# Rescheduling of the layer-0 opening: input rows, squares and first RMS statistic

A Trainium2 kernel in raw Bass, reviewed for correctness before it was run.

## The reference

~~~python
import math
import jax, jax.numpy as jnp
from jax import lax
import numpy as np
D_MODEL = 2048
BATCH = 1
SEQ = 256
DEPTH = 2
HEAD_DIM = 64
EPS = 1e-6
NEG = -1e30
A_WIDTH = D_MODEL // 2
A_BLOCKS = 16
A_BLOCK = A_WIDTH // A_BLOCKS
CONV_WIDTH = 4
RG_C = 8.0
B_HEADS = (D_MODEL // 2) // HEAD_DIM
B_WIDTH = B_HEADS * HEAD_DIM
DILATION_PAIRS = ((128, 1), (512, 4), (2048, 16))
EVEN_IN = 2 * A_WIDTH + 3 * B_WIDTH
EVEN_MIX = A_WIDTH + B_WIDTH
C_HEADS = D_MODEL // (2 * HEAD_DIM)
C_QK = HEAD_DIM
C_V = 2 * HEAD_DIM
ODD_IN = C_HEADS * (4 * C_QK + C_V)
ODD_MIX = C_HEADS * C_V
Q_BLOCK = 128
ROPE_THETA = 500000.0
ROT_DIM = HEAD_DIM // 4
D_FF = -(-8 * D_MODEL // (3 * 256)) * 256
N_EVEN = (DEPTH + 1) // 2
N_ODD = DEPTH // 2
kernel_name = "hybrid_rglru_dilated_diffattn_encoder"
def rms_norm(x, g):
    xf = x.astype(jnp.float32)
    y = xf * lax.rsqrt(jnp.mean(xf * xf, axis=-1, keepdims=True) + EPS)
    return (y * g.astype(jnp.float32)).astype(x.dtype)
def rope_tables(seq):
    pos = jnp.arange(seq, dtype=jnp.float32)
    inv = ROPE_THETA ** (-jnp.arange(0, ROT_DIM, 2, dtype=jnp.float32) / ROT_DIM)
    ang = pos[:, None] * inv[None, :]
    return jnp.cos(ang), jnp.sin(ang)
def apply_partial_rope(x, cos, sin):
    half = ROT_DIM // 2
    shp = (1, x.shape[1]) + (1,) * (x.ndim - 3) + (half,)
    c = cos.reshape(shp)
    s = sin.reshape(shp)
    x1 = x[..., :half].astype(jnp.float32)
    x2 = x[..., half:ROT_DIM].astype(jnp.float32)
    return jnp.concatenate([x1 * c - x2 * s, x2 * c + x1 * s,
                            x[..., ROT_DIM:].astype(jnp.float32)], axis=-1)
def _lin_combine(left, right):
    a_l, b_l = left
    a_r, b_r = right
    return a_l * a_r, a_r * b_l + b_r
def linear_scan(a, u, reverse):
    _, h = lax.associative_scan(_lin_combine, (a, u), reverse=reverse, axis=1)
    return h
def bidirectional_rglru(xc, w_r, b_r, w_i, b_i, lam):
    bsz, seq, _ = xc.shape
    xf = xc.astype(jnp.float32)
    xb = xf.reshape(bsz, seq, A_BLOCKS, A_BLOCK)
    r = jax.nn.sigmoid(jnp.einsum('bsne,dnef->dbsnf', xb, w_r.astype(jnp.float32)).reshape(2, bsz, seq, A_WIDTH)
                       + b_r.astype(jnp.float32)[:, None, None, :])
    i = jax.nn.sigmoid(jnp.einsum('bsne,dnef->dbsnf', xb, w_i.astype(jnp.float32)).reshape(2, bsz, seq, A_WIDTH)
                       + b_i.astype(jnp.float32)[:, None, None, :])
    log_a = -RG_C * r * jax.nn.softplus(-lam.astype(jnp.float32))[:, None, None, :]
    a = jnp.exp(log_a)
    u = jnp.sqrt(jnp.maximum(-jnp.expm1(2.0 * log_a), 0.0)) * (i * xf[None])
    h_fwd = linear_scan(a[0], u[0], reverse=False)
    h_bwd = linear_scan(a[1], u[1], reverse=True)
    return h_fwd + h_bwd
def dilated_branch(q, k, v, window, dilation):
    bsz, seq, nh, dh = q.shape
    half = window // (2 * dilation)
    blk = half
    L = seq // dilation
    nb = -(-L // blk)
    pad = nb * blk - L
    def by_residue(t):
        return t.reshape(bsz, L, dilation, nh, dh).transpose(0, 2, 1, 3, 4)
    def neighbours(t):
        tp = jnp.pad(t, ((0, 0), (0, 0), (blk, pad + blk), (0, 0), (0, 0)))
        tp = tp.reshape(bsz, dilation, nb + 2, blk, nh, dh)
        return jnp.concatenate([tp[:, :, :-2], tp[:, :, 1:-1], tp[:, :, 2:]], axis=3)
    qb = jnp.pad(by_residue(q), ((0, 0), (0, 0), (0, pad), (0, 0), (0, 0)))
    qb = qb.reshape(bsz, dilation, nb, blk, nh, dh)
    kb = neighbours(by_residue(k))
    vb = neighbours(by_residue(v))
    s = jnp.einsum('bdnqhe,bdnkhe->bdnhqk', qb, kb)
    rel = jnp.arange(3 * blk)[None, :] - blk - jnp.arange(blk)[:, None]
    band = jnp.abs(rel) <= half
    key_u = jnp.arange(nb)[:, None] * blk - blk + jnp.arange(3 * blk)[None, :]
    inrange = (key_u >= 0) & (key_u < L)
    valid = band[None, :, :] & inrange[:, None, :]
    s = jnp.where(valid[None, None, :, None, :, :], s, NEG)
    m = jnp.max(s, axis=-1, keepdims=True)
    p = jnp.exp(s - m)
    den = jnp.sum(p, axis=-1, keepdims=True)
    o = jnp.einsum('bdnhqk,bdnkhe->bdnqhe', p, vb) / den.transpose(0, 1, 2, 4, 3, 5)
    lse = (m + jnp.log(den))[..., 0].transpose(0, 1, 2, 4, 3)
    def back(t):
        t = t.reshape((bsz, dilation, nb * blk) + t.shape[4:])[:, :, :L]
        t = jnp.swapaxes(t, 1, 2)
        return t.reshape((bsz, seq) + t.shape[3:])
    return back(o), back(lse)
def dilated_mixture_attention(q, k, v):
    outs, lses = [], []
    for window, dilation in DILATION_PAIRS:
        o, l = dilated_branch(q, k, v, window, dilation)
        outs.append(o)
        lses.append(l)
    wts = jax.nn.softmax(jnp.stack(lses, axis=0), axis=0)
    return jnp.sum(wts[..., None] * jnp.stack(outs, axis=0), axis=0)
def even_mixer(h, w_in, conv_w, conv_b, w_r, b_r, w_i, b_i, lam, w_out, cos, sin):
    bsz, seq, _ = h.shape
    z = h @ w_in
    o1, o2, o3, o4 = A_WIDTH, 2 * A_WIDTH, 2 * A_WIDTH + B_WIDTH, 2 * A_WIDTH + 2 * B_WIDTH
    gate, xr, q, k, v = z[..., :o1], z[..., o1:o2], z[..., o2:o3], z[..., o3:o4], z[..., o4:]
    xc = lax.conv_general_dilated(
        xr, conv_w[:, None, :], window_strides=(1,),
        padding=[(CONV_WIDTH // 2, CONV_WIDTH - 1 - CONV_WIDTH // 2)],
        dimension_numbers=('NWC', 'WIO', 'NWC'), feature_group_count=A_WIDTH) + conv_b
    y_a = bidirectional_rglru(xc, w_r, b_r, w_i, b_i, lam) * jax.nn.gelu(gate.astype(jnp.float32))
    q = apply_partial_rope(q.reshape(bsz, seq, B_HEADS, HEAD_DIM), cos, sin) * (HEAD_DIM ** -0.5)
    k = apply_partial_rope(k.reshape(bsz, seq, B_HEADS, HEAD_DIM), cos, sin)
    v = v.reshape(bsz, seq, B_HEADS, HEAD_DIM).astype(jnp.float32)
    y_b = dilated_mixture_attention(q, k, v).reshape(bsz, seq, B_WIDTH)
    y = jnp.concatenate([y_a, y_b], axis=-1).astype(w_out.dtype)
    return y @ w_out
def diff_attention_mixer(h, w_in, lq1, lk1, lq2, lk2, subln, w_out, lam_init, cos, sin):
    bsz, seq, _ = h.shape
    z = h @ w_in
    qk_w = C_HEADS * 2 * C_QK
    q = z[..., :qk_w].reshape(bsz, seq, C_HEADS, 2, C_QK)
    k = z[..., qk_w:2 * qk_w].reshape(bsz, seq, C_HEADS, 2, C_QK)
    v = z[..., 2 * qk_w:].reshape(bsz, seq, C_HEADS, C_V).astype(jnp.float32)
    q = apply_partial_rope(q, cos, sin) * (C_QK ** -0.5)
    k = apply_partial_rope(k, cos, sin)
    f32 = jnp.float32
    lam = (jnp.exp(jnp.sum(lq1.astype(f32) * lk1.astype(f32)))
           - jnp.exp(jnp.sum(lq2.astype(f32) * lk2.astype(f32))) + lam_init)
    nq = seq // Q_BLOCK
    qb = jnp.swapaxes(q.reshape(bsz, nq, Q_BLOCK, C_HEADS, 2, C_QK), 0, 1)
    def block(qblk):
        s = jnp.einsum('bqhje,bkhje->bhjqk', qblk, k)
        p = jax.nn.softmax(s, axis=-1)
        att = p[:, :, 0] - lam * p[:, :, 1]
        return jnp.einsum('bhqk,bkhe->bqhe', att, v)
    o = jnp.swapaxes(lax.map(block, qb), 0, 1).reshape(bsz, seq, C_HEADS, C_V)
    o = rms_norm(o, subln) * (1.0 - lam_init)
    return o.reshape(bsz, seq, ODD_MIX).astype(w_out.dtype) @ w_out
def swiglu(h, w_gate, w_up, w_down):
    return (jax.nn.silu(h @ w_gate) * (h @ w_up)) @ w_down
def setup_inputs(seed: int = 0) -> dict:
    key = jax.random.key(seed)
    ks = iter(jax.random.split(key, 40))
    def nrm(shape, scale):
        return jax.random.normal(next(ks), shape, jnp.float32) * scale
    def gain(shape):
        return 1.0 + nrm(shape, 0.02)
    x = nrm((BATCH, SEQ, D_MODEL), 1.0)
    norm_mix_pre = gain((DEPTH, D_MODEL))
    norm_mix_post = gain((DEPTH, D_MODEL))
    norm_ffn_pre = gain((DEPTH, D_MODEL))
    norm_ffn_post = gain((DEPTH, D_MODEL))
    ev_w_in = nrm((N_EVEN, D_MODEL, EVEN_IN), D_MODEL ** -0.5)
    ev_conv_w = nrm((N_EVEN, CONV_WIDTH, A_WIDTH), CONV_WIDTH ** -0.5)
    ev_conv_b = nrm((N_EVEN, A_WIDTH), 0.02)
    ev_w_r = nrm((N_EVEN, 2, A_BLOCKS, A_BLOCK, A_BLOCK), A_BLOCK ** -0.5)
    ev_b_r = nrm((N_EVEN, 2, A_WIDTH), 0.02)
    ev_w_i = nrm((N_EVEN, 2, A_BLOCKS, A_BLOCK, A_BLOCK), A_BLOCK ** -0.5)
    ev_b_i = nrm((N_EVEN, 2, A_WIDTH), 0.02)
    a_c = jax.random.uniform(next(ks), (N_EVEN, 2, A_WIDTH), jnp.float32, 0.9, 0.999)
    base = a_c ** (1.0 / RG_C)
    ev_lam = jnp.log(base) - jnp.log1p(-base)
    ev_w_out = nrm((N_EVEN, EVEN_MIX, D_MODEL), EVEN_MIX ** -0.5)
    od_w_in = nrm((N_ODD, D_MODEL, ODD_IN), D_MODEL ** -0.5)
    od_lam_q1 = nrm((N_ODD, C_QK), 0.1)
    od_lam_k1 = nrm((N_ODD, C_QK), 0.1)
    od_lam_q2 = nrm((N_ODD, C_QK), 0.1)
    od_lam_k2 = nrm((N_ODD, C_QK), 0.1)
    od_subln = gain((N_ODD, C_V))
    od_w_out = nrm((N_ODD, ODD_MIX, D_MODEL), ODD_MIX ** -0.5)
    ffn_w_gate = nrm((DEPTH, D_MODEL, D_FF), D_MODEL ** -0.5)
    ffn_w_up = nrm((DEPTH, D_MODEL, D_FF), D_MODEL ** -0.5)
    ffn_w_down = nrm((DEPTH, D_FF, D_MODEL), D_FF ** -0.5)
    return {"x": x, "norm_mix_pre": norm_mix_pre, "norm_mix_post": norm_mix_post,
            "norm_ffn_pre": norm_ffn_pre, "norm_ffn_post": norm_ffn_post,
            "ev_w_in": ev_w_in, "ev_conv_w": ev_conv_w, "ev_conv_b": ev_conv_b,
            "ev_w_r": ev_w_r, "ev_b_r": ev_b_r, "ev_w_i": ev_w_i, "ev_b_i": ev_b_i,
            "ev_lam": ev_lam, "ev_w_out": ev_w_out,
            "od_w_in": od_w_in, "od_lam_q1": od_lam_q1, "od_lam_k1": od_lam_k1,
            "od_lam_q2": od_lam_q2, "od_lam_k2": od_lam_k2, "od_subln": od_subln,
            "od_w_out": od_w_out,
            "ffn_w_gate": ffn_w_gate, "ffn_w_up": ffn_w_up, "ffn_w_down": ffn_w_down}
def reference(x, norm_mix_pre, norm_mix_post, norm_ffn_pre, norm_ffn_post,
              ev_w_in, ev_conv_w, ev_conv_b, ev_w_r, ev_b_r, ev_w_i, ev_b_i, ev_lam, ev_w_out,
              od_w_in, od_lam_q1, od_lam_k1, od_lam_q2, od_lam_k2, od_subln, od_w_out,
              ffn_w_gate, ffn_w_up, ffn_w_down):
    seq = x.shape[1]
    cos, sin = rope_tables(seq)
    for layer in range(DEPTH):
        h = rms_norm(x, norm_mix_pre[layer])
        j = layer // 2
        if layer % 2 == 0:
            m = even_mixer(h, ev_w_in[j], ev_conv_w[j], ev_conv_b[j], ev_w_r[j], ev_b_r[j],
                           ev_w_i[j], ev_b_i[j], ev_lam[j], ev_w_out[j], cos, sin)
        else:
            lam_init = 0.8 - 0.6 * math.exp(-0.3 * layer)
            m = diff_attention_mixer(h, od_w_in[j], od_lam_q1[j], od_lam_k1[j], od_lam_q2[j],
                                     od_lam_k2[j], od_subln[j], od_w_out[j], lam_init, cos, sin)
        x = x + rms_norm(m.astype(x.dtype), norm_mix_post[layer])
        h = rms_norm(x, norm_ffn_pre[layer])
        f = swiglu(h, ffn_w_gate[layer], ffn_w_up[layer], ffn_w_down[layer])
        x = x + rms_norm(f.astype(x.dtype), norm_ffn_post[layer])
    return x
_drawn_inputs = setup_inputs
def setup_inputs(seed=0):
    import zlib
    import numpy as np
    out = dict(_drawn_inputs(seed))
    spreads = {}
    factors = {'norm_ffn_post': 3.466,
     'ev_b_r': 8.0,
     'ev_b_i': 8.0,
     'od_lam_k2': 3.777,
     'od_subln': 40.896,
     'od_lam_k1': 3.431}
    for name, (base, spread) in spreads.items():
        noise = np.random.default_rng([zlib.crc32(name.encode()), seed]).standard_normal(out[name].shape)
        drawn = base * np.exp(spread * noise) if base else spread * noise
        out[name] = __import__('jax').numpy.asarray(drawn.astype(out[name].dtype))
    for name, factor in factors.items():
        out[name] = (out[name] * factor).astype(out[name].dtype)
    return out
~~~

## The kernel before

This version passed the check below.

Parts that the change does not touch are left out, as marked.

~~~python
import math
from contextlib import ExitStack
import numpy as np
import concourse.bass as bass
from concourse import mybir
F32 = mybir.dt.float32
F32R = mybir.dt.float32r
BF16 = mybir.dt.bfloat16
ALU = mybir.AluOpType
ACT = mybir.ActivationFunctionType
AX = mybir.AxisListType
P = 128
T = 256
NT = T // P
D = 2048
KC = 512
KT = KC // P
NC = D // KC
EPS = 1e-6
NEG = -1e30
HD = 64
SCALE = HD ** -0.5
ROT = HD // 4
AW = D // 2
AT = AW // P
CONV = 4
DFF = -(-8 * D // (3 * 256)) * 256
NF = DFF // KC
CV = 2 * HD
LAM_INIT = 0.8 - 0.6 * math.exp(-0.3)
SCRATCH = 1024
RAW, HI, LO = 3, 4, 3
BLOCK_RAW = 8
POST_GAIN = 5
SPILLED = 6
HI_LEAD, LO_LEAD = 3, 2
PAR_SLOT = 8
RG_FIRST = 8
WARM_UP = 5
TILE_UNITS = 3
RG_X = 6
KEYS_SLOT = ((20, 31), (6, 12))
XP = T + CONV - 1
PAR = 3 * 2 * AT + (CONV + 1) * AT
C_LAM, C_BR, C_BI, C_CW, C_CB = 0, 2 * AT, 4 * AT, 6 * AT, 6 * AT + CONV * AT
HEADS_OF_GROUP = 8
SERIES = 9
class Task:
    def __init__(self, kind, b=0, layer=None, slot=None, passes=(0, 3), src=None, what=None, g=0, t=0, c=0, i=0,
# ... lines 50 to 56 left out
        self.rope = 0
        self.hi = self.e = self.m = self.stat = self.sq = self.update = self.gained = None
        self.prev_pt = self.tok_free = self.stage_free = None
class Slot:
    def __init__(self, u, kg, n, first, last, w, cb=0, region="h", layer=0):
# ... lines 62 to 64 left out
        self.adds, self.starts = w in ("ev_out", "od_out", "down"), w != "down" and kg == 0
        self.pre, self.early, self.mid, self.post = [], [], [], []
        self.b = self.block_e = self.block_m = None
ENTRIES = ("P1B", "P1A", "d0", "P5A", "d1", "P5B", "P6A", "P6B", "P3B",
           "P7A", "P7B", "P3A", "P2A", "d3", "P4A", "P2B", "P4B", "d2")
FIRST_ENTRIES = ("P1B", "P1A", "d0", "P5A", "d1", "P5B", "d3", "P6A", "P6B", "P3B",
                 "P7A", "P7B", "P3A", "P2A", "P4A", "P2B", "P4B", "d2")
DOWNS = ("d0", "d1", "d3", "d2")
LOADS = ("d0", "g2", "u2", "g0", "u1", "u0", "d1", "u3", "g1", "g3", "d3", "d2")
FIRST_LOADS = ("d0", "g2", "u2", "g0", "u0", "d1", "u1", "u3", "d3", "g1", "g3", "d2")
EARLY = FIRST_LOADS[:4]
FORMS = ("P5A", "P6A", "P6B", "P4B")
TRANSFERS = ("P5B", "P7A", "P7B", "P4A")
PAIRS = {"A": (0, 1), "B": (2, 3)}
LEFT = ("S1A", "S1B", "S2A", "S4A", "S2B", "S4B", "S3A", "S3B")
TOTALS = ("S1A", "S3A", "S2A", "S4A", "S1B", "S3B", "S2B", "S4B")
HEAD_LEFT = LEFT[:1]
LEFT_OF = {"P5": "S1", "P6": "S2", "P7": "S3", "P3": "S4"}
BANKS = 3
# ... lines 84 to 88 left out
                 "P2": ("g", second), "P3": ("u", second)}[name[:2]]
    return f"{column}{k}"
def addend_of(name):
    first, second = PAIRS[name[2]]
    return {"P5": f"u{first}", "P6": f"u{second}", "P4": f"g{second}", "P7": f"u{second}"}[name[:2]]
class Body:
    def __init__(self, layer, j, index, u, e, m, n_head):
        self.layer, self.j, self.index, self.first = layer, j, index, j == 0
        self.base, self.e, self.m = u, e, m
        self.u = {name: u + i for i, name in enumerate(FIRST_ENTRIES if j == 0 else ENTRIES)}
        self.head_gate, self.head_up, self.next, self.prev = n_head, n_head + 1, None, None
        self.form = {name: len(FORMS) * index + i + 1 for i, name in enumerate(FORMS)}
    def last(self, product):
        return max(self.u[product + "A"], self.u[product + "B"])
    def down_half(self, j, t):
        h = 2 * len(DOWNS) * self.index + 2 * DOWNS.index(f"d{j}") + t
        return h % BANKS, h // BANKS
def drains(index, k):
    return (2 * len(DOWNS) * (index + 1) + BANKS - 1 - k) // BANKS
def loads_of(body):
    return FIRST_LOADS[len(EARLY):] if body.first else LOADS
class Part:
    def __init__(self, layer=0, tasks=None, bodies=None, tail=None):
        self.layer, self.tasks, self.bodies, self.tail = layer, tasks, bodies, tail
class Tail:
    def __init__(self, e, m):
        self.e, self.m = e, m
def ahead(u, lead):
    return u + 1 + min(lead, 1 + max(u, 0) // 2)
class Plan:
    def __init__(self):
        self.u = self.n = self.e = self.m = self.heads = self.ropes = 0
        self.stats = self.squares = self.updates = self.xm = 0
        self.y_gains, self.y_counts = {"pool": 0, "dve": 0}, {}
        self.source = {}
        self.ready, self.read, self.pt, self.parts = {}, {}, {}, []
        self.stat, self.update, self.squared, self.y_gained = {}, {}, {}, {}
        self.bodies = self.scores = self.products = 0
        self.place, self.after, self.heads_of, self.head_units, self.x_read, self.wholes, self.last_body = {}, {}, [], [], [], {}, []
        self.last_ups = []
    def slot(self, w, kg, n, first, last, **where):
        self.u += 1
        return Slot(self.u - 1, kg, n, first, last, w, **where)
def mixer_slots(plan, layer):
    slots, evacs, b = [], {}, 2 * layer
    def unit(w, kg, cb, region, first, last):
        slots.append(plan.slot(w, kg, plan.n, first, last, cb=cb, region=region, layer=layer))
        plan.n += last
    if layer == 0:
        order = ([("xr", g, 2 + g) for g in range(2)] + [("gate", g, g) for g in range(2)]
                 + [(w, g, 4 + 2 * i + g) for g in range(2) for i, w in enumerate("qkv")])
        groups, w_in, w_out = 2, "ev_in", "ev_out"
    else:
        columns = {"q": 0, "k": 4, "v": 8}
        order = [(w, g, columns[w] + g) for g in range(4) for w in ("qkv" if g else "qvk")]
        groups, w_in, w_out = 4, "od_in", "od_out"
    def put(slot, front=False, **what):
        task = Task(layer=layer, b=b, **what)
        slots[slot].post.insert(0, task) if front else slots[slot].post.append(task)
        return task
    for kg in range(NC):
        for i, (_, _, cb) in enumerate(order[:2]):
            slots.append(plan.slot(w_in, kg, plan.n + i, kg == 0, kg == NC - 1, cb=cb, region="h", layer=layer))
    plan.n += 2
    for i, (what, g, cb) in enumerate(order):
        if i < 2:
            s = len(slots) - 2 + i
        else:
            for kg in range(NC):
                unit(w_in, kg, cb, "h", kg == 0, kg == NC - 1)
            s = len(slots) - 1
        head_free = plan.heads + HEADS_OF_GROUP * (g - 1) if g >= 2 else 0
        evacs[what, g] = put(s, kind="evac", what=what, g=g, n=slots[s].n, u=slots[s].u, s=s, head_free=head_free)
        if what in ("q", "k"):
            evacs[what, g].rope = plan.ropes
            plan.ropes += NT
    n_in = len(slots)
    for kg in range(NC):
        for cb in range(NC):
            unit(w_out, kg, cb, "y", True, True)
    for (what, g), evac in evacs.items():
        if what != "v":
            for t in range(NT):
                if (what, g) == ("xr", 0):
                    slots[evac.s + 1].mid.append(Task("T", b, layer, src=what, g=g, t=t, evac=evac))
                else:
                    put(evac.s + 1 + (what in ("q", "k")), kind="T", src=what, g=g, t=t, evac=evac)
    starts = [evacs["v", g].s + 1 + 2 * (layer == 0 and g == 0) for g in range(groups)]
    if layer == 1:
        starts[0] = evacs["k", 0].s + 3
    for s in range(len(slots)):
        for kind, lag in (("s0", 0), ("pt", 1), ("pv", 2), ("s", 0)):
            for g, start in enumerate(starts):
                i = s - start - lag
                if 0 <= i < HEADS_OF_GROUP:
                    n = plan.heads + HEADS_OF_GROUP * g + i
                    if kind == "pv" and layer == 0:
                        slots[s].early.insert(0, Task(kind, b, layer, g=g, i=i, n=n, v_group=evacs["v", g].n))
                        continue
                    task = put(s, kind=kind, g=g, i=i, n=n, v_group=evacs["v", g].n)
                    if kind == "pt" and layer == 1:
                        slots[s].early.append(Task("difference", n=task.n))
    for g, start in enumerate(starts):
        kg = g + 2 if layer == 0 else g
        last_head = plan.heads + HEADS_OF_GROUP * (g + 1) - 1
        if layer == 1:
            put(start + HEADS_OF_GROUP + 1, kind="heads", g=g)
            slots[start + HEADS_OF_GROUP + 2].early.append(Task("heads_scale", g=g))
        for t in range(NT):
            s = n_in if kg == 2 else start + HEADS_OF_GROUP + 2
            if layer == 1 and g < groups - 1:
                s += 1
            task = Task("T", b, layer, src="tok", g=kg, t=t, head=last_head)
            slots[s].post.insert(t if kg == 2 else len(slots[s].post), task)
    plan.heads += HEADS_OF_GROUP * groups
    if layer == 0:
        slot_of = [(12, 17, 21, 25)[i // 2] + 2 * (i % 2) for i in range(AT)]
        for i, s in enumerate(slot_of):
            put(RG_FIRST + i, kind="rg_conv", i=i)
            put(s, kind="rg_gates", i=i)
            slots[s + 1].mid.append(Task("rg_decay", b, layer, i=i))
            if i % 2 == 0:
                for j in range(2):
                    put(s + 3, kind="rg_root", i=i + j)
            put(s + 3 - i % 2, kind="rg_scan", i=i)
            if i + 2 < AT:
                put(s + RAW + 1, kind="gate_weights", i=i + 2)
        for i, s in enumerate(slot_of):
            put(s + 4 - i % 2, front=i < AT - 1, kind="rg_out", i=i)
        for i in range(2):
            put(PAR_SLOT + 2, kind="gate_weights", i=i)
        for i in range(4):
            put(PAR_SLOT + i, kind="par", i=i)
    for i, s in enumerate(KEYS_SLOT[layer]):
        put(s, kind="zero_keys", i=i)
    put(len(slots) - 12, kind="gains")
    slots[-12].post[-1].b = b + 1
    return slots
def half(slot, t, after_high=(), after_low=()):
    if not after_high and not after_low:
        return [Task("half", slot=slot, t=t)]
    high, low, rest = (Task("half", slot=slot, t=t, passes=(j, j + 1)) for j in range(3))
    return [high, *after_high, low, *after_low, rest]
def hi(u):
    return Task("hi", u=u)
def lo(u):
    return Task("lo", u=u)
def add_output(slot, t):
    return [Task("add_output", slot=slot, t=t)] if slot.adds else []
def run(slots):
    tasks = []
    for s in slots:
        tasks += s.pre + half(s, 0) + s.early
        tasks += [hi(u) for u in range(max(TILE_UNITS, ahead(s.u - 1, HI_LEAD)), ahead(s.u, HI_LEAD))]
        tasks += [lo(u) for u in range(max(TILE_UNITS, ahead(s.u - 1, LO_LEAD)), ahead(s.u, LO_LEAD))]
        tasks += add_output(s, 0) + s.mid + half(s, 1) + add_output(s, 1) + s.post
    return tasks
def head_end(slots, body):
    def left(name):
        return Task("sums", 2 * body.layer + 1, body.layer, what=name)
    def total(name):
        return Task("left_total", 2 * body.layer + 1, body.layer, what=name)
    def high_ahead(before, s):
        return [hi(u) for u in range(ahead(before, HI_LEAD), ahead(s.u, HI_LEAD))]
    def low_ahead(before, s):
        return [lo(u) for u in range(ahead(before, LO_LEAD), ahead(s.u, LO_LEAD))]
    gate, up = slots
    tasks = half(gate, 0) + [total(TOTALS[2])]
    tasks += high_ahead(gate.u - 1, gate) + low_ahead(gate.u - 1, gate) + [left(name) for name in HEAD_LEFT]
    tasks += half(gate, 1) + gate.post + half(up, 0) + [Task("early_load", src=body, what=name) for name in EARLY[2:]] + [total(TOTALS[3]), Task("spill", 2 * body.layer + 1, slot=up)]
    tasks += high_ahead(gate.u, up) + half(up, 1) + low_ahead(gate.u, up) + up.post
    return tasks
def boundary_tasks(b):
    return (lambda c, t: Task("update", b, c=c, t=t), lambda c, t: Task("T", b, src="x", g=c, t=t),
            lambda c, t: Task("square", b, c=c, t=t))
def first_boundary(slots):
    square = boundary_tasks(0)[2]
    for c, s in ((2, 3), (3, 4)):
        slots[s].early += [Task("input_T", c=c), Task("input_lo", c=c)]
    slots[7].early.append(Task("load_parameters"))
    slots[4].early += [square(c, t) for c in range(2) for t in range(NT)]
    slots[5].early += [Task("input", c=c) for c in range(NC)]
    slots[5].early.append(Task("rms_x", 0))
    tile_units = [Task("tile_unit", slot=slot, u=slot.u) for slot in slots[:TILE_UNITS]]
    tasks = [task for task in run(slots) if not (task.kind == "half" and task.slot.u < TILE_UNITS)]
    def place(kind, u):
        return next(i for i, task in enumerate(tasks) if task.kind == kind and task.u == u)
    last_squares = place("hi", 7)
    tasks[last_squares:last_squares] = [square(c, t) for c in range(2, NC) for t in range(NT)]
    tasks.insert(place("evac", 6), tasks.pop(place("hi", 9)))
    tile_units.insert(2, Task("input_T", c=1))
    return tile_units + tasks
def y_tasks(b):
    return (lambda slot, t: Task("add_output", slot=slot, t=t), lambda slot, t: Task("y_square", b, slot=slot, t=t),
            lambda t: Task("rms_y", b, t=t), lambda c, t, engine="pool": Task("y_gain", b, c=c, t=t, what=engine))
def boundary(b, before, after):
    update, turn, square = boundary_tasks(b)
    add, y_square, rms_y, y_gain = y_tasks(b)
    s0, s1, s2, s3 = before
    a0, a1, a2, a3, a4, a5 = after
    u = s0.u
    tasks = half(s0, 0, [hi(u + 3)]) + half(s0, 1) + half(s1, 0, [lo(u + 2)], [hi(u + 4), add(s0, 1)])
    tasks += half(s1, 1, [], [lo(u + 3)]) + [add(s1, 0), y_square(s1, 0), hi(u + 5), add(s0, 0)] + half(s2, 0)
    tasks += [y_gain(1, 0, "dve"), lo(u + 4), add(s2, 0)] + half(s3, 0, [y_square(s0, 0)], [y_gain(0, 0, "dve")])
    tasks += [y_square(s2, 0), add(s3, 0), y_square(s3, 0), y_gain(2, 0), rms_y(0)] + half(s2, 1, [], [add(s1, 1)])
    tasks += [y_square(s0, 1), update(0, 0), add(s2, 1), hi(u + 6), lo(u + 5)]
    tasks += half(s3, 1, [turn(0, 0), y_square(s1, 1)])
    tasks += [add(s3, 1), update(1, 0), y_gain(0, 1, "dve"), y_gain(1, 1), y_square(s2, 1), y_square(s3, 1), rms_y(1), update(0, 1)]
    tasks += half(a0, 0) + [lo(u + 6), turn(1, 0)] + half(a1, 0, [], [turn(0, 1), y_gain(3, 1, "dve")])
    tasks += half(a2, 0) + [update(1, 1), hi(u + 7)] + half(a0, 1)
    tasks += [update(2, 0), square(2, 0), hi(u + 8), y_gain(3, 0, "dve"), lo(u + 7), square(0, 1), update(3, 0), y_gain(2, 1, "dve"), update(2, 1), turn(2, 0), square(1, 0)]
    tasks += half(a1, 1) + half(a3, 0, [turn(1, 1)]) + [hi(u + 9), turn(2, 1), square(1, 1), update(3, 1)]
    tasks += half(a2, 1) + half(a3, 1, [hi(u + 10)]) + [lo(u + 8), turn(3, 0), lo(u + 9)] + half(a4, 0)
    tasks += [hi(u + 11), lo(u + 10), turn(3, 1), lo(u + 11)]
    if b % 2:
        tasks += [Task("left_total", b, b // 2, what=name) for name in TOTALS[:2]]
    tasks += [square(0, 0), hi(u + 12)] + half(a4, 1)
    tasks += half(a5, 0, [], [square(2, 1)]) + [square(3, 1)] + half(a5, 1) + [square(3, 0), Task("rms_x", b)]
    return tasks
def last_boundary(b, before):
    update, turn, square = boundary_tasks(b)
    add, y_square, rms_y, y_gain = y_tasks(b)
    s0, s1, s2, s3 = before
    u = s0.u
    tasks = half(s0, 0) + [hi(u + 3), lo(u + 2)] + half(s1, 0) + [add(s0, 0), y_square(s0, 0), y_gain(0, 0)]
    tasks += half(s2, 0) + [add(s1, 0), y_square(s1, 0), y_gain(1, 0)] + half(s0, 1)
    tasks += [add(s2, 0), y_square(s2, 0), y_gain(2, 0), lo(u + 3), add(s0, 1), y_square(s0, 1), y_gain(0, 1)]
    tasks += half(s1, 1) + [add(s1, 1), y_square(s1, 1), y_gain(1, 1)] + half(s3, 0) + half(s2, 1)
    tasks += [add(s3, 0), y_square(s3, 0), rms_y(0), y_gain(3, 0, "dve"), add(s2, 1), y_square(s2, 1)]
    tasks += [update(0, 0), update(1, 0), Task("store", c=0, n=2, t=0), update(2, 0), update(3, 0), Task("store", c=2, n=2, t=0)]
    tasks += half(s3, 1) + [add(s3, 1), y_square(s3, 1), y_gain(2, 1, "dve"), rms_y(1), y_gain(3, 1, "dve")]
    tasks += [update(0, 1), update(1, 1), Task("store", c=0, n=2, t=1), update(2, 1), Task("store", c=2, n=1, t=1)]
    tasks += [update(3, 1), Task("store", c=3, n=1, t=1)]
    return tasks
def with_early_loads(tasks, body):
    ready = max(i for i, task in enumerate(tasks)
                if task.kind == "y_gain" and task.what == "pool" or task.kind == "T" and task.g == 1 and task.t == 1)
    early = [Task("early_load", src=body, what=name) for name in EARLY[:2]]
    return tasks[:ready + 1] + early + tasks[ready + 1:]
def number(plan, tasks):
    for task in tasks:
        if task.kind == "T":
            task.e = plan.e
            plan.e += 1
            if task.src != "x":
                plan.read["tok" if task.src == "tok" else "stage", task.t] = task.e
            key = {"x": ("x", task.b), "tok": ("y", task.layer)}.get(task.src, (task.src, task.layer))
            plan.ready[(*key, task.g, task.t)] = task.e
            plan.source[(*key, task.g, task.t)] = task
            if task.src == "tok":
                task.m = plan.m
                plan.m += 1
            if task.src == "x":
                task.m = plan.xm
                task.update = plan.update.get((task.b, task.g, task.t))
                plan.xm += KT
        elif task.kind == "s0":
            task.m = plan.products
            plan.scores += 1
        elif task.kind == "pv":
            task.m = plan.scores
            plan.products += 1
        elif task.kind == "pt":
            task.e = plan.e
            plan.e += 1
            plan.pt[task.n] = task.e
        elif task.kind in ("rms_x", "rms_y"):
            task.stat, task.sq = plan.stats, plan.squares
            plan.stat[task.kind, task.b, task.t] = plan.stats
            plan.stats += 1
        elif task.kind in ("square", "y_square"):
            task.sq, task.update = plan.squares, plan.update.get((task.b, task.c, task.t))
            task.stat = plan.stat.get(("rms_x", task.b - 1, 0))
            plan.squares += 1
            if task.kind == "y_square":
                plan.squared[task.b, task.slot.cb, task.t] = plan.squares
        elif task.kind == "y_gain":
            task.sq, task.gained = plan.squared[task.b, task.c, task.t], plan.y_gains[task.what]
            plan.y_gained[task.b, task.c, task.t] = task.what, plan.y_gains[task.what]
            plan.y_gains[task.what] += 1
            plan.y_counts[task.b] = dict(plan.y_gains)
        if task.kind in ("evac", "silu"):
            task.stat = plan.stat["rms_x", task.b, 0]
        if task.kind == "update":
            if task.b:
                task.stat, task.update = plan.stat["rms_y", task.b, task.t], plan.updates
                task.m = plan.y_gained[task.b, task.c, task.t]
                plan.update[task.b, task.c, task.t] = plan.updates
                plan.updates += 1
        if task.kind in ("evac", "update", "pv", "s", "silu", "gate_up"):
            task.tok_free = [plan.read.get(("tok", t)) for t in range(NT)]
            task.stage_free = [plan.read.get(("stage", t)) for t in range(NT)]
        if task.kind == "s":
            task.prev_pt = plan.pt.get(task.n - 1)
        if task.kind == "half" and not task.slot.recurrent:
            region, kg = task.slot.lhs
            key = ("x", task.slot.b) if region == "h" else ("y", task.slot.layer)
            if region == "h" and task.slot.b == 0:
                task.m, task.hi = KT * (kg + 1), "xT"
            elif task.slot.w == "down":
                task.e, task.m = task.slot.block_e + task.t, task.slot.block_m + task.t
            else:
                turn = plan.source[(*key, kg, task.t)]
                task.e, task.m, task.hi = turn.e, turn.m, turn.src
def gains_after(tasks, slot, b):
    i = next(i for i, task in enumerate(tasks) if task.kind == "half" and task.slot is slot and task.t == 0)
    tasks[i + 1:i + 1] = [Task("gains", b), Task("reload", b)]
def make_plan():
    plan, before = Plan(), None
    for layer in range(2):
        slots = mixer_slots(plan, layer)
        plan.heads_of.append(plan.heads)
        n_gate, n_up = plan.n, plan.n + 1
        head = [plan.slot(w, kg, n, kg == 0, kg == NC - 1, layer=layer)
                for kg in range(NC) for w, n in (("gate", n_gate), ("up", n_up))]
        for b, part in ((2 * layer, slots), (2 * layer + 1, head)):
            for slot in part:
                slot.b = b
        head[-2].post.append(Task("silu", 2 * layer + 1, n=n_gate, u=head[-2].u))
        head[-1].post.append(Task("gate_up", n=n_gate, u=head[-1].u))
        bodies = [Body(layer, j, plan.bodies + j, plan.u + len(ENTRIES) * j, 0, 0, n_gate)
                  for j in range(NF - 1)]
        for body, after in zip(bodies, bodies[1:]):
            body.next, after.prev = after, body
        plan.head_units.append([slot.u for slot in head])
        plan.last_ups.append(head[-1].u)
        plan.bodies += NF - 1
        plan.last_body.append(plan.bodies - 1)
        plan.u += len(ENTRIES) * (NF - 1)
        plan.n += 2 + NC
        n_start = 2 * NC - 2 if before else 2 * NC
        start = boundary(2 * layer, before, slots[:n_start]) if before else first_boundary(slots[:n_start])
        tasks = (start + run(slots[n_start:-NC]) + with_early_loads(boundary(2 * layer + 1, slots[-NC:], head[:-2]), bodies[0]) + head_end(head[-2:], bodies[0]))
        if before:
            gains_after(tasks, before[2], 2 * layer)
        number(plan, tasks)
        b = 2 * layer + 1
        turns = [task for task in tasks if task.kind == "T" and task.src == "x" and task.b == b]
        plan.x_read.append((max(task.sq for task in tasks if task.kind == "square" and task.b == b) + 1,
                            max(task.e for task in turns) + 1))
        for task in turns:
            if task.g >= 2:
                plan.wholes[task.e] = len(plan.wholes) + 1
        plan.parts.append(Part(layer, tasks=tasks))
        for j in range(NF - 1):
            body = bodies[j]
            body.e, body.m = plan.e, plan.m
            plan.e += NT
            plan.m += NT
        plan.parts.append(Part(layer, bodies=bodies, tail=Tail(plan.e, plan.m)))
        assert plan.e % 2 == 0 and plan.n % 2 == 0
        plan.e += NT
        plan.m += NT
        for t in range(NT):
            plan.read["tok", t] = plan.e - NT + t
        before = [plan.slot("down", 0, plan.n - NC + cb, True, True, cb=cb, region="y", layer=layer) for cb in range(NC)]
        for slot in before:
            slot.block_e, slot.block_m = plan.e - NT, plan.m - NT
    tasks = last_boundary(4, before)
    gains_after(tasks, before[2], 4)
    number(plan, tasks)
    plan.parts.append(Part(tasks=tasks))
    place_loads(plan)
    return plan
class Place:
    def __init__(self, buf, count, free):
        self.buf, self.count, self.free = buf, count, free
def place_loads(plan):
    count, free = [0] * BLOCK_RAW, [()] * BLOCK_RAW
    def take(key, buffers, released):
        buf = min(buffers, key=lambda i: max((when for _, _, when in free[i]), default=-1))
        count[buf] += 1
        plan.place[key] = Place(buf, count[buf], [wait[:2] for wait in free[buf]])
        free[buf] = released
    def released(body, name):
# ... lines 464 to 475 left out
    for part in plan.parts:
# ... lines 477 to 483 left out
        for body in part.bodies or ():
            for name in loads_of(body):
                take((body.index, name), range(BLOCK_RAW), released(body, name))
            for name in ENTRIES:
                plan.place[body.u[name]] = plan.place[body.index, weight_of(name)]
        if part.bodies:
            for buf in (POST_GAIN, SPILLED, SPILLED + 1):
                plan.after[part.layer, buf] = [wait[:2] for wait in free[buf]]
def trunk(nc, x, norm_mix_pre, norm_mix_post, norm_ffn_pre, norm_ffn_post,
# ... lines 493 to 500 left out
    with ExitStack() as ctx:
        def sb(name, shape, dt=F32):
            return ctx.enter_context(nc.sbuf_tensor(name, shape, dt))
        def sem(name):
            return ctx.enter_context(nc.semaphore(name))
# ... lines 506 to 516 left out
        with ExitStack() as attention:
            vb = [attention.enter_context(nc.sbuf_tensor(f"vb{i}", [P, NT, KC], F32)) for i in range(2)]
            kz = attention.enter_context(nc.sbuf_tensor("kz", [P, KT, 2, T], F32))
# ... lines 520 to 575 left out
        acc = [[ctx.enter_context(nc.psum_tensor(f"acc{i}{t}", [P, KC], F32)) for t in range(NT)] for i in range(2)]
        tp = [ctx.enter_context(nc.psum_tensor(f"tp{i}", [P, KT, P], F32)) for i in range(2)]
        heads = ctx.enter_context(nc.psum_tensor("heads", [P, 4, T], F32))
# ... lines 579 to 582 left out
        x0_in = [sem(f"x0_in{k}") for k in range(KT)]
        xT_in = [None] + [sem(f"xT_in{c}") for c in range(1, NC)]
        x0_hi = sem("x0_hi")
        xT_hi = sem("xT_hi")
# ... lines 587 to 596 left out
        t_hi = sem("t_hi")
        x_in = [sem(f"x_in{c}") for c in range(NC)]
        ident_in = sem("ident_in")
        par_in = sem("par_in")
# ... lines 601 to 666 left out
        RG_ACT, RG_DECAY, RG_SCAN, RG_OUT = 8, 2, 5, 2
        PREP = 25
# ... lines 669 to 680 left out
        def transfer_done(eng, body, name):
            eng.wait_ge(transferred[name], 16 * (body.index + 1))
        def operand(lhs, hi, k, t):
            region, kg = lhs
            if region == "y" and kg < 2:
                src = y_hi if hi else y_lo
            else:
                src, kg = (h_hi if hi else h_lo), kg - 2 * (region == "y")
            return src[:, kg * KT + k, t * P:(t + 1) * P]
        def region_of(task):
# ... lines 691 to 699 left out
        def _(sp):
# ... lines 701 to 715 left out
            def spill(b, slot):
                place = plan.place[slot.u]
                sp.wait_ge(landed[place.buf], 16 * place.count)
                sp.wait_ge(upd_done, 1 + max(plan.update[b, c, t] for c in range(NC) for t in range(NT)))
                for t in range(NT):
                    sp.dma_start(out_rows[:, t, :], xs[:, t, :]).then_inc(spilled[t], 16)
# ... lines 722 to 725 left out
            def load(key, src):
                place = plan.place[key]
                wait_free(place.free)
                sp.dma_start(raw[place.buf][:, :, :], src.rearrange("(k p) n -> p k n", p=P)).then_inc(landed[place.buf], 16)
            def input_chunk(c):
                cols = slice(c * KC, (c + 1) * KC)
# ... lines 732 to 783 left out
            def task_of(task):
# ... lines 785 to 794 left out
                elif task.kind == "reload":
                    reload(task.b)
                elif task.kind == "input":
                    input_chunk(task.c)
                    if task.c == 0:
# ... lines 800 to 825 left out
        def _(act):
# ... lines 827 to 838 left out
            def chunk_hi(c):
                act.wait_ge(xT_in[c], 16)
                for kt in range(c * KT, (c + 1) * KT):
                    tile_hi(kt)
            def hi(u, body=None, name=None):
                place = plan.place[u]
                if name in TRANSFERS:
                    transfer_done(act, body, name)
                elif name in FORMS:
                    act.wait_ge(form_done, body.form[name])
                else:
                    act.wait_ge(landed[place.buf], 16 * place.count)
                if u >= HI:
                    act.wait_ge(unit_done, u - HI + 1)
                act.activation(w_hi[u % HI][:, :, :], raw[place.buf][:, :, :], ACT.Copy).then_inc(hi_done, 1)
            def square(task):
                if task.sq:
                    act.wait_ge(sq_done, task.sq)
# ... lines 857 to 997 left out
            def task_of(task):
                if task.kind == "T":
                    transposed(task)
                elif task.kind in ("square", "y_square"):
                    square(task)
                elif task.kind == "hi":
                    hi(task.u)
                elif task.kind == "sums":
                    left_high(task.what, task.layer)
# ... lines 1007 to 1043 left out
            def high(body, name):
                hi(body.u[name], body, name)
            def copy(body, name):
                act.wait_ge(unit_done, body.last(name) + 1)
# ... lines 1048 to 1082 left out
            def block(body):
                def high_next(name):
                    u = body.base + len(ENTRIES) + ENTRIES.index(name)
                    if body.next:
                        hi(u, body.next, name)
                    else:
                        hi(u)
                unload(body.prev, 2, 0)
                seed(body, 0, 1)
# ... lines 1092 to 1190 left out
        def _(pe):
# ... lines 1192 to 1254 left out
            def task_of(task):
                if task.kind == "half":
# ... lines 1257 to 1263 left out
                    if slot.recurrent:
                        pe.wait_ge(rg_out, RG_OUT * KT * (slot.kg + 1))
                        product(slot.u, slot.n, slot.lhs, slot.first, slot.last, task.t, task.passes)
                        return
                    if task.hi == "xT":
                        product(slot.u, slot.n, slot.lhs, slot.first, slot.last, task.t, task.passes, high=(xT_hi, task.m - 1),
                                low=(xT_lo, task.m))
                        return
                    high = (x_hi, task.m + KT) if task.hi == "x" else (t_hi, task.m + 1)
                    product(slot.u, slot.n, slot.lhs, slot.first, slot.last, task.t, task.passes, high=high,
                            low=(tp_free[task.e % 2], task.e // 2 + 1))
# ... lines 1275 to 1495 left out
        def _(dve):
# ... lines 1497 to 1514 left out
            def lo(u):
                dve.wait_ge(hi_done, u + 1)
                if u >= LO:
                    dve.wait_ge(unit_done, u - LO + 1)
                dve.tensor_tensor(w_lo[u % LO][:, :, :], raw[plan.place[u].buf][:, :, :],
                                  w_hi[u % HI][:, :, :].bitcast(F32), ALU.subtract).then_inc(lo_done, 1)
            def form(body, name):
                place = plan.place[body.index, addend_of(name)]
                dve.wait_ge(landed[place.buf], 16 * place.count)
                total = raw[plan.place[body.index, weight_of(name)].buf][:, :, :]
                if name[:2] == "P7":
                    place_first = plan.place[body.index, weight_of(name)]
                    dve.wait_ge(landed[place_first.buf], 16 * place_first.count)
                    if "P5" + name[2] in TRANSFERS:
                        transfer_done(dve, body, "P5" + name[2])
                dve.tensor_tensor(total, total, raw[place.buf][:, :, :], ALU.add).then_inc(form_done, 1)
            def operand_lo(e, m, hi_ap, lo_ap):
                dve.wait_ge(t_hi, m + 1)
                dve.tensor_tensor(lo_ap, tp[e % 2][:, :, :], hi_ap.bitcast(F32), ALU.subtract).then_inc(tp_free[e % 2], 1)
            def left_total(name, layer):
# ... lines 1535 to 1544 left out
                if pair == "A":
                    if name == "S1A":
                        dve.wait_ge(pv_done, plan.heads_of[layer])
                        whole(s1, second, 1)
                        whole(s3, first, 1)
                        dve.wait_ge(left_part, NC * layer + 2)
                    elif name == "S3A":
                        whole(s2, first, 0)
                        dve.wait_ge(left_part, NC * layer + 3)
                    elif name == "S4A":
                        whole(s4, second, 0)
                        dve.wait_ge(left_part, NC * layer + 4)
                elif name == "S1B":
                    dve.wait_ge(whole_done, 8 * (layer + 1))
# ... lines 1559 to 1905 left out
        def _(pool):
# ... lines 1907 to 1992 left out
            def transfer(body, name):
                total, part = plan.place[body.index, weight_of(name)], plan.place[body.index, addend_of(name)]
                pair = name[2]
                if name[:2] == "P7":
# ... lines 1997 to 2024 left out
_INS = ["x", "norm_mix_pre", "norm_mix_post", "norm_ffn_pre", "norm_ffn_post", "ev_w_in", "ev_conv_w", "ev_conv_b",
        "ev_w_r", "ev_b_r", "ev_w_i", "ev_b_i", "ev_lam", "ev_w_out", "od_w_in", "od_lam_q1", "od_lam_k1",
        "od_lam_q2", "od_lam_k2", "od_subln", "od_w_out", "ffn_w_gate", "ffn_w_up", "ffn_w_down"]
def kernel(**inputs):
# ... lines 2029 to 2038 left out
    args = [nc.dram_tensor(f"in_{n}", a.shape, mybir.dt.from_np(a.dtype), kind="ExternalInput").ap()
            for n, a in arrays.items()]
    args.append(nc.dram_tensor("out_0", arrays["x"].shape, F32, kind="ExternalOutput").ap())
# ... lines 2042 to 2045 left out
~~~

## The change

The opening of layer 0 competes for DMA and ScalarE time with the first weight units. The change moves the load of the row-layout input one slot later. The squares that feed the first RMS statistic move with it, so that the high parts of units 6 and 7 are made first. The statistic is still placed ahead of the first evacuation, at unit 6.

~~~diff
--- before.py
+++ after.py
@@ -265,16 +265,16 @@
     square = boundary_tasks(0)[2]
     for c, s in ((2, 3), (3, 4)):
         slots[s].early += [Task("input_T", c=c), Task("input_lo", c=c)]
     slots[7].early.append(Task("load_parameters"))
-    slots[4].early += [square(c, t) for c in range(2) for t in range(NT)]
-    slots[5].early += [Task("input", c=c) for c in range(NC)]
+    slots[5].early += [square(c, t) for c in range(2) for t in range(NT)]
+    slots[6].early += [Task("input", c=c) for c in range(NC)]
     slots[5].early.append(Task("rms_x", 0))
     tile_units = [Task("tile_unit", slot=slot, u=slot.u) for slot in slots[:TILE_UNITS]]
     tasks = [task for task in run(slots) if not (task.kind == "half" and task.slot.u < TILE_UNITS)]
     def place(kind, u):
         return next(i for i, task in enumerate(tasks) if task.kind == kind and task.u == u)
-    last_squares = place("hi", 7)
+    last_squares = place("hi", 8)
     tasks[last_squares:last_squares] = [square(c, t) for c in range(2, NC) for t in range(NT)]
     tasks.insert(place("evac", 6), tasks.pop(place("hi", 9)))
     tile_units.insert(2, Task("input_T", c=1))
     return tile_units + tasks
~~~

## The check

The check is the build for the chip, then a run in the instruction-level simulator with its race detector on. The run must end, and the outputs must be finite and agree with the reference within bounds. The ways it can end:

A. it passes
B. a data race: two accesses to the same memory (SBUF, PSUM or DRAM) that nothing orders, a PSUM bank conflict among them
C. a semaphore race: a wait that different increments can meet, or an increment or clear that is not ordered with a wait and can change what the wait sees
D. deadlock or hang: instructions wait on each other for ever, whether the build finds the cycle, the simulator stops, or the run times out
E. NaN or inf turns up in an output or on the way
F. wrong values: finite, but they differ from the reference by more than the check allows
G. a read of memory that was never written or still holds another tile's data, or an access out of bounds
H. the build refuses the kernel: no space, an operand or instruction that the hardware rules do not allow, or a check of the builder such as low-precision accumulation
I. the chip stops the program with an error

## The review, before the run

Only task order changes. The semaphore targets are derived from that order by `number`, so the review rebuilds the list.

**Where the high parts fall.** With `HI_LEAD` 3, `ahead(3)` is 6, `ahead(4)` is 8 and `ahead(5)` is 9. Slot 4 therefore emits hi 6 and hi 7, and slot 5 emits hi 8. In `run`, `s.early` comes before the hi tasks of the same slot.

**Old order.**
- Slot 4: four squares (c = 0, 1), hi 6, four squares (c = 2, 3), hi 7.
- Slot 5: inputs, `rms_x`, hi 8.
- `rms_x` follows all eight squares, and `task.stat, task.sq = plan.stats, plan.squares` gives it `sq` = 8.

**New order.**
- Slot 4: hi 6, hi 7.
- Slot 5 early: four squares (c = 0, 1), then `slots[5].early.append(Task("rms_x", 0))`.
- `last_squares = place("hi", 8)` then inserts the squares of c = 2, 3 directly before hi 8. That point is after everything in slot 5's `early`, so it is after `rms_x`.
- `number` walks this list and gives `rms_x` `sq` = 4. The squares of chunks 2 and 3 get 4 to 7.

This is the least trusted place. The statistic needs the sums of squares of all 2048 columns, that is four chunks by two row tiles. Its wait now covers only chunks 0 and 1.

**Does anything else order the late squares against the statistic?** `square` waits for `sq_done` at its own number, which orders ScalarE against its own earlier squares only. The guard against overwriting sums still in use is `plan.stat.get(("rms_x", task.b - 1, 0))`. For b = 0 that key is absent, so it yields None.

The body of `rms_x` is not shown. If it runs on VectorE, as seems likely, it is released at `sq_done` = 4. The same value releases ScalarE's square of (2, 0), so the read of the chunk 2 and 3 partial sums and the writes of them have no order in either direction.

If those sums are read first, they have never been written and the simulator holds NaN there. That NaN would reach the scale used by `evac` and then the output. If `rms_x` had a ScalarE stage that waited for the reduction, the late squares would be ordered after the read. The fault would then appear as an uninitialised read or a NaN instead of a race.

**Deadlock.** The squares need the rows that SP loads in slot 6. Lines of the SP stream are hidden, so this is not fully closed. ScalarE finishes hi 6 and hi 7 before the squares, and VectorE finishes lo 6 (slot 4) before `rms_x`. A weight load up to unit 9, reusing three buffers, would need only lo 6. A wait on lo 7 would close a cycle, but nothing shown asks for that so early.

**Checked and found safe.**
- `sq_done` has one producer, and the eight squares keep consecutive numbers in ScalarE order. Later boundaries still count from 8.
- `plan.stat["rms_x", 0, 0]` exists before the `evac` of unit 6 is numbered, so no key is missing.
- Moving hi 9 next to `place("evac", 6)` is unaffected, since hi 9 is still emitted in slot 6.
- The `input_T` and `input_lo` tasks of chunks 2 and 3 stay in slots 3 and 4, so the PE waits on `xT_hi` and `xT_lo` are the same.
- The order of hi and lo tasks is unchanged, so the `hi_done`, `lo_done` and `unit_done` counts keep their meaning.
- No shape, dtype, allocation or PSUM bank changes.

The expected first report is the race on the per-chunk sums, between the statistic's read and the squares of chunks 2 and 3. A NaN check that fires when the reduction executes could come ahead of it.

Chances: A 3%, B 53%, C 2%, D 7%, E 17%, F 4%, G 13%, H 1%, I 0%.

Forecast: B.

## The result

The version read memory that it had not written, or went out of bounds.

~~~text
RuntimeError: Attempt to read data for sbuf tensor small (id: 43) accessed memory that's partially uninitialized
~~~

## The repair

A later version passed the same check. Against the failing version:

~~~diff
--- before.py
+++ after.py
@@ -262,19 +262,19 @@
     return (lambda c, t: Task("update", b, c=c, t=t), lambda c, t: Task("T", b, src="x", g=c, t=t),
             lambda c, t: Task("square", b, c=c, t=t))
 def first_boundary(slots):
     square = boundary_tasks(0)[2]
     for c, s in ((2, 3), (3, 4)):
         slots[s].early += [Task("input_T", c=c), Task("input_lo", c=c)]
     slots[7].early.append(Task("load_parameters"))
     slots[5].early += [square(c, t) for c in range(2) for t in range(NT)]
     slots[6].early += [Task("input", c=c) for c in range(NC)]
-    slots[5].early.append(Task("rms_x", 0))
+    slots[6].early.append(Task("rms_x", 0))
     tile_units = [Task("tile_unit", slot=slot, u=slot.u) for slot in slots[:TILE_UNITS]]
     tasks = [task for task in run(slots) if not (task.kind == "half" and task.slot.u < TILE_UNITS)]
     def place(kind, u):
         return next(i for i, task in enumerate(tasks) if task.kind == kind and task.u == u)
     last_squares = place("hi", 8)
     tasks[last_squares:last_squares] = [square(c, t) for c in range(2, NC) for t in range(NT)]
     tasks.insert(place("evac", 6), tasks.pop(place("hi", 9)))
     tile_units.insert(2, Task("input_T", c=1))
     return tile_units + tasks
~~~

## Why

**The cause.** `first_boundary` places the squares, the inputs and `rms_x` by two methods. Most go into a slot's `early` list by slot number. The squares of chunks 2 and 3 are spliced in later, at the position of a named high part: `last_squares = place("hi", 8)`. The failing version moved the splice point from `hi 7` to `hi 8` but left `slots[5].early.append(Task("rms_x", 0))` in slot 5.

**Where the splice lands.** `ahead(3)` is 6, `ahead(4)` is 8 and `ahead(5)` is 9, so slot 4 emits hi 6 and hi 7, and slot 5 emits hi 8. `run` puts `s.early` ahead of the high parts of the same slot. The relevant tasks of slot 5 are therefore:

1. four squares, chunks 0 and 1
2. `rms_x`
3. four squares, chunks 2 and 3
4. hi 8

In the passing version the late squares sat before hi 7, still in slot 4, and `rms_x` followed in slot 5.

**From list order to wait.** `number` sets `task.stat, task.sq = plan.stats, plan.squares` when it meets the statistic, and raises `plan.squares` by one per square. In the passing order `rms_x` gets 8. In the failing order it gets 4, and the squares of chunks 2 and 3 are numbered 4 to 7 after it. A wait built from that value is satisfied when half of the eight sums exist.

This is boundary 0, the first use of these sums. The statistic then reads sums for four chunks by two row tiles, up to half of them not yet written. That fits the message: `small` is "partially uninitialized", not wholly so.

**The repair.** Its one changed line is `slots[6].early.append(Task("rms_x", 0))`. The splice stays before hi 8 in slot 5, so all eight squares now precede the statistic and it gets `sq` = 8 again. `evac` of unit 6 is in slot 6's `post`, after `early`, so `plan.stat["rms_x", 0, 0]` still exists when the evacuation is numbered. This cures the fault: the missing dependency returns, and nothing is pre-filled to quiet the check. The repaired version passed.

**What was not wrong in itself.** The moves of the chunk 0 and 1 squares to slot 5, of the inputs to slot 6, and of the splice to hi 8 all stand unchanged in the passing version. Of the three, the splice is the one that put squares behind the statistic, and it did so because the statistic stayed in slot 5. The `hi 9` move and the `input_T` lines have no part in it.

**What is not settled.** The body of `rms_x`, the layout of `small` and the reading engine are in omitted lines. That the refused read is the statistic's read of the sums is inferred from the count and from the one-line repair. The output does not show whether the race detector would also have objected had the run gone on.

## On a chip

Yes, harm is likely: the statistic could be formed from whatever bytes lay in SBUF for chunks 2 and 3, giving a wrong scale to layer 0, and the result would depend on timing. This rests on the `sq` count in the code, with the reading instruction inferred, and on the Trainium skill's "Trainium Architecture — The Big Picture", which says engines run independently and that unsynchronised access to the same memory is a real hazard. No chip run is shown.

## The review in hindsight

The review found the cause exactly: `rms_x` precedes the spliced squares, so "`number` walks this list and gives `rms_x` `sq` = 4." It then chose B at 53% and left G at 13%.

The step that went wrong is "The expected first report is the race on the per-chunk sums". It ranked the race report first with nothing in the code to settle the order of the checks, though its next sentence allowed that a NaN check on the read could come ahead. It also treated unwritten memory mainly as a source of NaN ("the simulator holds NaN there"), which sent more chance to E than to G.

The code pointed towards G. At b = 0 these sums have no earlier writer in the plan, and the read, if `rms_x` waits on its `sq`, is released at `sq_done` = 4, the very value at which the square of (2, 0) is only allowed to start. The sums of (2, 1), (3, 0) and (3, 1) are further back still. The read was therefore very likely to meet unwritten bytes, and a check on the read can fire before the conflicting writes take place. The review's own sentence "they have never been written" was the better basis for the letter.

The deadlock suspicion was left open in the review; the repaired version keeps the same input and square slots and passed.

## What to carry to other kernels

When wait targets are computed by walking a task list, moving a producer past its consumer may raise no error in the generator: here it quietly lowered the consumer's wait. After any reordering, recount the number that each consumer receives, here 4 instead of 8. Take special care where some tasks are placed by slot and others are spliced in at a searched position. If nothing earlier has written the bytes that the early consumer reads, expect an uninitialised read as well as a missing order.
